# Window attention: zero-padded two-group layout for the low half of the keys, its move into the merge area, and the schedule of the last block's gated merge

A Trainium2 kernel in raw Bass, reviewed for correctness before it was run.

## The reference

~~~python
import jax, jax.numpy as jnp
from jax import lax
import numpy as np
D_MODEL = 1024
BATCH = 1
SEQ = 1024
DEPTH = 1
MEM_LEN = 256
EPS = 1e-6
CONV_WIDTH = 3
A_WIDTH = D_MODEL // 2
HEAD_DIM = 64
ATTN_WIDTH = D_MODEL // 2
N_Q_HEADS = ATTN_WIDTH // HEAD_DIM
N_KV_HEADS = N_Q_HEADS // 4
KV_WIDTH = N_KV_HEADS * HEAD_DIM
WINDOW = 128
BLOCK = 128
ROPE_THETA = 500000.0
ROT_DIM = HEAD_DIM // 4
MEM_HEADS = 4
MEM_HEAD_DIM = D_MODEL // 8
MEM_WIDTH = MEM_HEADS * MEM_HEAD_DIM
N_BRANCHES = 3
IN_SIZES = (A_WIDTH, A_WIDTH, A_WIDTH, A_WIDTH,
            ATTN_WIDTH, KV_WIDTH, KV_WIDTH, ATTN_WIDTH,
            MEM_WIDTH, MEM_WIDTH,
            N_BRANCHES * D_MODEL)
IN_WIDTH = sum(IN_SIZES)
kernel_name = "hybrid_gated_conv_swa_memxattn_block"
def rms_norm(x, g):
    xf = x.astype(jnp.float32)
    y = xf * lax.rsqrt(jnp.mean(xf * xf, axis=-1, keepdims=True) + EPS)
    return (y * g.astype(jnp.float32)).astype(x.dtype)
def partial_rope(t, pos):
    half = ROT_DIM // 2
    inv_freq = jnp.power(jnp.float32(ROPE_THETA), -jnp.arange(half, dtype=jnp.float32) * (2.0 / ROT_DIM))
    ang = pos.astype(jnp.float32)[:, None] * inv_freq[None, :]
    cos = jnp.cos(ang)[None, :, None, :]
    sin = jnp.sin(ang)[None, :, None, :]
    tr = t[..., :ROT_DIM].astype(jnp.float32)
    t1, t2 = tr[..., :half], tr[..., half:]
    rot = jnp.concatenate([t1 * cos - t2 * sin, t2 * cos + t1 * sin], axis=-1).astype(t.dtype)
    return jnp.concatenate([rot, t[..., ROT_DIM:]], axis=-1)
def short_gated_conv(b, c, u, w_conv):
    s = u.shape[1]
    cu = jnp.pad(c * u, ((0, 0), (1, 1), (0, 0)))
    y = cu[:, :s] * w_conv[0] + cu[:, 1:s + 1] * w_conv[1] + cu[:, 2:] * w_conv[2]
    return b * y
def window_attention_with_sink(q, k, v, sink):
    bsz, s, hq, dh = q.shape
    hkv = k.shape[2]
    grp = hq // hkv
    nb = s // BLOCK
    qb = q.reshape(bsz, nb, BLOCK, hkv, grp, dh)
    pad = ((0, 0), (BLOCK, BLOCK), (0, 0), (0, 0))
    kp = jnp.pad(k, pad).reshape(bsz, nb + 2, BLOCK, hkv, dh)
    vp = jnp.pad(v, pad).reshape(bsz, nb + 2, BLOCK, hkv, dh)
    kw = jnp.concatenate([kp[:, :nb], kp[:, 1:nb + 1], kp[:, 2:]], axis=2)
    vw = jnp.concatenate([vp[:, :nb], vp[:, 1:nb + 1], vp[:, 2:]], axis=2)
    qpos = jnp.arange(nb)[:, None] * BLOCK + jnp.arange(BLOCK)[None, :]
    kpos = (jnp.arange(nb)[:, None] - 1) * BLOCK + jnp.arange(3 * BLOCK)[None, :]
    valid = ((jnp.abs(qpos[:, :, None] - kpos[:, None, :]) <= WINDOW)
             & (kpos >= 0)[:, None, :] & (kpos < s)[:, None, :])
    scores = jnp.einsum('bnqhgd,bnkhd->bnhgqk', qb, kw,
                        preferred_element_type=jnp.float32) * (dh ** -0.5)
    scores = jnp.where(valid[None, :, None, None], scores, -jnp.inf)
    sink_l = sink.astype(jnp.float32).reshape(hkv, grp)[None, None, :, :, None, None]
    m = jnp.maximum(jnp.max(scores, axis=-1, keepdims=True), sink_l)
    p = jnp.exp(scores - m)
    p = p / (jnp.sum(p, axis=-1, keepdims=True) + jnp.exp(sink_l - m))
    out = jnp.einsum('bnhgqk,bnkhd->bnqhgd', p.astype(v.dtype), vw)
    return out.reshape(bsz, s, hq * dh)
def memory_cross_attention(q, mk, mv):
    dm = q.shape[-1]
    scores = jnp.einsum('bshd,bmhd->bhsm', q, mk,
                        preferred_element_type=jnp.float32) * (dm ** -0.5)
    p = jax.nn.softmax(scores, axis=-1)
    out = jnp.einsum('bhsm,bmhd->bshd', p.astype(mv.dtype), mv)
    return out.reshape(q.shape[0], q.shape[1], -1)
def hybrid_layer(x, mem, g_pre, w_in, w_conv, attn_sink, g_mem, w_mem_kv,
                 w_up_a, w_up_b, w_up_m, w_out, g_post):
    bsz, s, d = x.shape
    h = rms_norm(x, g_pre)
    proj = h @ w_in
    idx = list(np.cumsum(IN_SIZES)[:-1])
    (a_b, a_c, a_x, a_z, b_q, b_k, b_v, b_z, m_q, m_z, gate_logits) = jnp.split(proj, idx, axis=-1)
    ya = short_gated_conv(a_b, a_c, a_x, w_conv) * jax.nn.silu(a_z)
    ua = ya @ w_up_a
    pos = jnp.arange(s)
    q = partial_rope(b_q.reshape(bsz, s, N_Q_HEADS, HEAD_DIM), pos)
    k = partial_rope(b_k.reshape(bsz, s, N_KV_HEADS, HEAD_DIM), pos)
    v = b_v.reshape(bsz, s, N_KV_HEADS, HEAD_DIM)
    yb = window_attention_with_sink(q, k, v, attn_sink) * jax.nn.silu(b_z)
    ub = yb @ w_up_b
    mn = rms_norm(mem, g_mem)
    mkv = mn @ w_mem_kv
    mk, mv = jnp.split(mkv, 2, axis=-1)
    mlen = mem.shape[1]
    ym = memory_cross_attention(m_q.reshape(bsz, s, MEM_HEADS, MEM_HEAD_DIM),
                                mk.reshape(bsz, mlen, MEM_HEADS, MEM_HEAD_DIM),
                                mv.reshape(bsz, mlen, MEM_HEADS, MEM_HEAD_DIM)) * jax.nn.silu(m_z)
    um = ym @ w_up_m
    gates = jax.nn.sigmoid(gate_logits.astype(jnp.float32)).astype(x.dtype).reshape(bsz, s, N_BRANCHES, d)
    merged = gates[:, :, 0] * ua + gates[:, :, 1] * ub + gates[:, :, 2] * um
    out = merged @ w_out
    return x + rms_norm(out, g_post)
def setup_inputs(seed: int = 0) -> dict:
    key = jax.random.key(seed)
    ks = jax.random.split(key, 14)
    f32 = jnp.float32
    nrm = lambda k, shape, fan_in: jax.random.normal(k, shape, f32) * (fan_in ** -0.5)
    gain = lambda k, shape: 1.0 + 0.05 * jax.random.normal(k, shape, f32)
    return {
        "x": jax.random.normal(ks[0], (BATCH, SEQ, D_MODEL), f32),
        "mem": jax.random.normal(ks[1], (BATCH, MEM_LEN, D_MODEL), f32),
        "g_pre": gain(ks[2], (DEPTH, D_MODEL)),
        "w_in": nrm(ks[3], (DEPTH, D_MODEL, IN_WIDTH), D_MODEL),
        "w_conv": nrm(ks[4], (DEPTH, CONV_WIDTH, A_WIDTH), CONV_WIDTH),
        "attn_sink": 0.5 * jax.random.normal(ks[5], (DEPTH, N_Q_HEADS), f32),
        "g_mem": gain(ks[6], (DEPTH, D_MODEL)),
        "w_mem_kv": nrm(ks[7], (DEPTH, D_MODEL, 2 * MEM_WIDTH), D_MODEL),
        "w_up_a": nrm(ks[8], (DEPTH, A_WIDTH, D_MODEL), A_WIDTH),
        "w_up_b": nrm(ks[9], (DEPTH, ATTN_WIDTH, D_MODEL), ATTN_WIDTH),
        "w_up_m": nrm(ks[10], (DEPTH, MEM_WIDTH, D_MODEL), MEM_WIDTH),
        "w_out": nrm(ks[11], (DEPTH, D_MODEL, D_MODEL), D_MODEL),
        "g_post": gain(ks[12], (DEPTH, D_MODEL)),
    }
def reference(x, mem, g_pre, w_in, w_conv, attn_sink, g_mem, w_mem_kv,
              w_up_a, w_up_b, w_up_m, w_out, g_post):
    for l in range(DEPTH):
        x = hybrid_layer(x, mem, g_pre[l], w_in[l], w_conv[l], attn_sink[l], g_mem[l],
                         w_mem_kv[l], w_up_a[l], w_up_b[l], w_up_m[l], w_out[l], g_post[l])
    return x
_drawn_inputs = setup_inputs
def setup_inputs(seed=0):
    import zlib
    import numpy as np
    out = dict(_drawn_inputs(seed))
    spreads = {}
    factors = {'attn_sink': 64.0, 'g_mem': 8.0, 'w_up_b': 5.012}
    for name, (base, spread) in spreads.items():
        noise = np.random.default_rng([zlib.crc32(name.encode()), seed]).standard_normal(out[name].shape)
        drawn = base * np.exp(spread * noise) if base else spread * noise
        out[name] = __import__('jax').numpy.asarray(drawn.astype(out[name].dtype))
    for name, factor in factors.items():
        out[name] = (out[name] * factor).astype(out[name].dtype)
    return out
~~~

## The kernel before

This version passed the check below.

Parts that the change does not touch are left out, as marked.

~~~python
from contextlib import ExitStack, contextmanager
import numpy as np
import concourse.bass as bass
from concourse import mybir
P = 128
D = 1024
SEQ = 1024
KC = D // P
NB = SEQ // P
HALF = 512
AW = D // 2
AC = AW // P
HEAD = 64
GROUP = 4
HEADS = 8
MEM = 256
MHEADS = 4
WIN = 3 * P
EPS = 1e-6
ROPE_THETA = 500000.0
ROT = HEAD // 4
BANKS = (2, 0, 1)
F32 = mybir.dt.float32
F32R = mybir.dt.float32r
ALU = mybir.AluOpType
ACT = mybir.ActivationFunctionType
AX = mybir.AxisListType
T_QKV = 0
T_CONV = T_QKV + 2 + AC
T_MA = T_CONV + 4 * AC
T_ZB = T_MA + 2 * KC
T_MQ = T_ZB + AC
T_MEM = T_MQ + AC
T_MB = T_MEM + 2 * MHEADS
T_ZM = T_MB + 2 * KC
T_MM = T_ZM + AC
T_OUT = T_MM + 2 * KC
Q0, K0, V0, QZ0, P0, PT0, VW0 = 0, 4096, 5120, 6144, 7168, 8704, 10240
SIG0, KWL0, OS0, AREA_A = 11008, 12032, 12416, 12928
MK0, MV0, MX0, MNH0, MNL0 = 4096, 5120, 6144, 8192, 10240
MKL0, MPT0, MP0, MQH0, MQL0 = 6144, 7168, 8192, 9216, 9728
GP0, TO0 = 8192, 9216
QRAW0, SWAP0, COS0, SIN0, ROT0, VT0 = 0, 1024, 2048, 3072, 4096, 5120
CU0, TA0, CS0 = 2048, 4096, 5120
QL0, KWH0 = 6144, 7168
def await_count(eng, sem, count):
    if not (isinstance(count, int) and count == 0):
        eng.wait_ge(sem, count)
class Chain:
    def __init__(self, eng, sem):
        self.eng, self.sem, self.base, self.inside, self.turn = eng, sem, 0, 0, None
    def link(self, ins):
        self.inside += 1
        ins.then_inc(self.sem, 1)
        at = self.base + self.inside
        if self.turn is not None:
            i, first, per = self.turn
            at = (i - first) * per + at if first else i * per + at
        self.eng.wait_ge(self.sem, at)
    @contextmanager
    def loop(self, first, end, per):
        self.base, self.inside = self.base + self.inside, 0
        with self.eng.Fori(first, end) as i:
            self.turn = (i, first, per)
            yield i
        assert self.inside == per, (self.inside, per)
        self.base, self.inside, self.turn = self.base + per * (end - first), 0, None
def hybrid_layer(nc, x, mem, w8, wup, wmem, wout, g_pre, g_mem, g_post, w_conv, sink,
                 cos, sin, mask, ident_in, out):
    ctx = ExitStack()
    with ctx:
        def sb(name, shape, dt=F32):
            return ctx.enter_context(nc.sbuf_tensor(name, shape, dt))
        def psum(name, shape):
            return ctx.enter_context(nc.psum_tensor(name, shape, F32))
        def sem(name):
            return ctx.enter_context(nc.semaphore(name))
        h_hi = sb("h_hi", [P, KC, SEQ], F32R)
        h_lo = sb("h_lo", [P, KC, SEQ], F32R)
        y_hi = sb("y_hi", [P, AC, SEQ], F32R)
        y_lo = sb("y_lo", [P, AC, SEQ], F32R)
        def two_names(name, shape):
            with nc.sbuf_tensor(name, shape, F32) as as_f32:
                pass
            return as_f32, sb(name + "_r", shape, F32R)
        area_m, area_mr = two_names("area_m", [P, KC * SEQ])
        area_a, area_r = two_names("area_a", [P, AREA_A])
        units, units_r = two_names("units", [P, 3, 2, D])
        raw, w_hi, w_lo = units[:, 0, :, :], units_r[:, 1, :, :], units_r[:, 2, :, :]
        maskb = sb("maskb", [P, 5 * P])
        ident = sb("ident", [P, P])
        gpre = sb("gpre", [P, KC])
        gmem = sb("gmem", [P, KC])
        wconv = sb("wconv", [P, 3, AC])
        sinkb = sb("sinkb", [P, HEADS])
        st = sb("st", [P, 12, 8])
        merged = area_m[:, :].rearrange("p (k s) -> p k s", k=KC)
        qT = area_a[:, Q0:K0].rearrange("p (c s) -> p c s", c=AC)
        kT = area_a[:, K0:K0 + SEQ]
        vtok = area_a[:, V0:V0 + SEQ].rearrange("p (b d) -> p b d", b=NB)
        q_stack = area_r[:, QZ0:QZ0 + 2 * GROUP * P].rearrange("p (g h q) -> p g h q", g=2, h=GROUP)
        q_stack_f32 = q_stack.bitcast(F32)
        q_low = area_m[:, QL0:QL0 + GROUP * P].rearrange("p (h q) -> p h q", h=GROUP)
        k_hi = area_mr[:, KWH0:KWH0 + 2 * WIN].rearrange("p (g k) -> p g k", g=2)
        k_lo = area_r[:, KWL0:KWL0 + WIN]
        probs = area_a[:, P0:P0 + GROUP * WIN].rearrange("p (h k) -> p h k", h=GROUP)
        probsT_hi = area_r[:, PT0:PT0 + 3 * GROUP * P].rearrange("p (j n) -> p j n", j=3)
        probsT_lo = units_r[:, :, 1, AW:D]
        v_pair = area_r[:, VW0:VW0 + 3 * 2 * P].rearrange("p (j g d) -> p j g d", j=3, g=2)
        o_side = area_a[:, OS0:OS0 + HALF]
        sig = area_a[:, SIG0:SIG0 + SEQ]
        conv_c = area_m[:, CS0:CS0 + SEQ]
        conv_cu = area_m[:, CU0:CU0 + SEQ + 2]
        conv_t = area_m[:, TA0:TA0 + SEQ]
        q_raw = area_m[:, QRAW0:QRAW0 + SEQ]
        q_swap = area_m[:, SWAP0:SWAP0 + SEQ]
        cosb = area_m[:, COS0:COS0 + SEQ]
        sinb = area_m[:, SIN0:SIN0 + SEQ]
        rot_t = area_m[:, ROT0:ROT0 + SEQ]
        vT = area_m[:, VT0:VT0 + SEQ]
        mk_hi = area_r[:, MK0:MK0 + MHEADS * MEM].rearrange("p (h m) -> p h m", h=MHEADS)
        mk_lo = area_r[:, MKL0:MKL0 + MHEADS * MEM].rearrange("p (h m) -> p h m", h=MHEADS)
        mv = area_a[:, MV0:MV0 + 2 * AW].rearrange("p (b d) -> p b d", b=2)
        memx = area_a[:, MX0:MX0 + 2 * D].rearrange("p (b d) -> p b d", b=2)
        mn_hi = area_r[:, MNH0:MNH0 + KC * MEM].rearrange("p (k m) -> p k m", k=KC)
        mn_lo = area_r[:, MNL0:MNL0 + KC * MEM].rearrange("p (k m) -> p k m", k=KC)
        mprobs = area_a[:, MP0:MP0 + MHEADS * MEM].rearrange("p (h m) -> p h m", h=MHEADS)
        mprobsT = area_a[:, MPT0:MPT0 + 2 * MHEADS * P].rearrange("p (b h q) -> p b h q", b=2, h=MHEADS)
        mq_hi = area_r[:, MQH0:MQH0 + MHEADS * P].rearrange("p (h q) -> p h q", h=MHEADS)
        mq_lo = area_r[:, MQL0:MQL0 + MHEADS * P].rearrange("p (h q) -> p h q", h=MHEADS)
        wout_raw = area_a[:, 0:KC * D]
        gpostb = area_a[:, GP0:GP0 + D]
# ... lines 133 to 138 left out
        pm = psum("pm", [P, 2, SEQ])
        sa = psum("sa", [P, 3, HALF])
        pv = psum("pv", [P, HALF])
        x_landed = [sem(f"x_landed{b}") for b in range(NB)]
# ... lines 143 to 178 left out
        def _(sp):
# ... lines 180 to 200 left out
            def move_qk(i):
                sp.wait_ge(qk_staged, i + 1)
                for g in range(2):
                    own, other = slice(g * HEAD, (g + 1) * HEAD), slice((1 - g) * HEAD, (2 - g) * HEAD)
                    sp.dma_start(q_stack_f32[other, g, :, :], q_low[own, :, :]).then_inc(qk_moved, 16)
                    sp.dma_start(k_hi[other, g, :].bitcast(F32), k_hi[own, g, :].bitcast(F32)).then_inc(qk_moved, 16)
            move_qk(0)
            for i in range(2):
# ... lines 209 to 255 left out
            for half in range(2):
                sp.wait_ge(out_ready, NB + half)
                cols = slice(half * HALF, (half + 1) * HALF)
                sp.dma_start(out[SEQ - P:SEQ, cols], tout[:, 1, cols]).then_inc(stored[1], 16)
            sp.wait_ge(stored[0], 16 * (NB // 2))
# ... lines 261 to 279 left out
        def _(pe):
            def product(t_half, p, chunks, src_hi, src_lo, nth, first=0, last=None, ready=None):
                last = 2 * chunks if last is None else last
                if first == 0:
                    await_count(pe, drained[p], t_half)
                for step in range(first, last):
                    half, k = divmod(step, chunks)
                    if ready is not None:
                        ready(step)
                    if step == 0:
                        pe.wait_ge(hi_made, nth)
                        pe.wait_ge(lo_made, nth)
                    cols = slice(half * HALF, (half + 1) * HALF)
                    hi, lo = w_hi[:, p, k * P:(k + 1) * P], w_lo[:, p, k * P:(k + 1) * P]
                    pe.matmul(pm[:, p, cols], hi, src_hi[:, k, cols], start=(k == 0), stop=False)
# ... lines 295 to 298 left out
                    elif k == chunks - 1 and chunks == AC:
                        mm.then_inc(up_half_done, 1)
            def from_h(i, t0, q=0, first=0, last=None, ready=None):
                product((t0 + q) // 2 + i, q % 2, KC, h_hi, h_lo, 2 * i + (t0 + q + 1),
                        first, last, ready)
            def from_y(i, t0, first=0, last=None):
                product(t0 // 2 + i, 1, AC, y_hi, y_lo, 2 * i + (t0 + 2), first, last)
            spare = [sa[:, 0, :], sa[:, 1, :], sa[:, 2, :], pv[:, :]]
            def turn_x(n, pairs=(0, 1)):
                half, k = divmod(n, KC)
# ... lines 309 to 318 left out
                        pe.wait_ge(xs_made, pair + 1)
                        for n in range(4):
                            turn_x(n, (pair,))
                elif step + 3 < 2 * KC:
                    if step + 3 == KC:
                        pe.wait_ge(xs_made, 4)
                    turn_x(step + 3)
                pe.wait_ge(h_made, step + 1)
            pe.wait_ge(ident_landed, 32)
            for q in range(2 + AC):
                p = q % 2
                from_h(0, T_QKV, q, ready=turn_then_wait if q == 0 else None)
                if q == 2:
                    pe.wait_ge(drained[1], 1)
                    for n in range(2):
                        for b in range(4):
                            mm = pe.transpose(sa[:, n, b * P:(b + 1) * P],
                                              vT[:, (4 * n + b) * P:(4 * n + b + 1) * P], ident[:, :])
                        mm.then_inc(v_turned, 1)
            def conv_tile(j, q, first=0, last=None):
                product(2 * j + (T_CONV + q) // 2, q % 2, KC, h_hi, h_lo, 4 * j + (T_CONV + q + 1), first, last)
            with pe.Fori(0, AC - 1) as j:
                for q in range(4):
                    conv_tile(j, q)
            def scores(i, g):
                if g == 0:
                    pe.wait_ge(qk_moved, 64 * i + 64)
                own = slice(g * HEAD, (g + 1) * HEAD)
                for h in range(GROUP):
                    b = BANKS[h % 3]
                    if h < 3:
                        if isinstance(i, int) and i == g == 0:
                            pe.wait_ge(v_made, 2)
                        else:
                            pe.wait_ge(pt_lo_made, 6 * i + (3 * g + h - 2))
                    else:
                        pe.wait_ge(masked, 8 * i + (4 * g + 1))
                    pe.matmul(sa[:, b, 0:WIN], q_stack[:, g, h, :], k_hi[:, g, :], start=True, stop=False)
                    pe.matmul(sa[:, b, 0:WIN], q_stack[own, g, h, :], k_lo[own, :],
                              start=False, stop=True).then_inc(scored, 1)
            def turn_probs(i, g):
                pe.wait_ge(p_ready, 2 * i + (g + 1))
                for j, bank in enumerate(BANKS):
                    for h in range(GROUP):
                        mm = pe.transpose(sa[:, bank, h * P:(h + 1) * P], probs[:, h, j * P:(j + 1) * P], ident[:, :])
                    mm.then_inc(turned, 1)
            def values(i, g):
                if g == 0:
                    pe.wait_ge(v_staged, i + 1)
                await_count(pe, o_taken, 2 * i + g)
                blocks = {0: (0, 1), NB - 1: (1, 2)}.get(i, (0, 1, 2)) if isinstance(i, int) else (0, 1, 2)
                for j in blocks:
                    pe.wait_ge(pt_hi_made, 6 * i + (3 * g + j + 1))
                    pe.wait_ge(pt_lo_made, 6 * i + (3 * g + j + 1))
                    for n, pr in enumerate((probsT_hi, probsT_lo)):
                        mm = pe.matmul(pv[:, :], v_pair[:, j, g, :], pr[:, j, :], start=(j == blocks[0] and n == 0),
                                       stop=(j == blocks[-1] and n == 1))
                mm.then_inc(pv_done, 1)
            def merge_a(i, first=False):
                if not first:
                    scores(i, 0)
                    values(i - 1, 1)
                n = 13 if first else 10
                from_h(i, T_MA, 0, 0, n)
                turn_probs(i, 0)
                from_h(i, T_MA, 0, n, n + 2)
# ... lines 385 to 446 left out
            with pe.Fori(0, KC) as i:
# ... lines 448 to 450 left out
                for b in range(2):
                    pe.wait_ge((pt_hi_made, pt_lo_made)[b], i + 6 * NB)
                    for h in range(2 * b, 2 * b + 2):
                        for n, (q, k) in enumerate(((mq_hi, mk_hi), (mq_hi, mk_lo), (mq_lo, mk_hi))):
                            mm = pe.matmul(sa[:, b, (h % 2) * MEM:(h % 2 + 1) * MEM], q[:, h, :], k[:, h, :],
                                           start=(n == 0), stop=(n == 2))
                    mm.then_inc(mscored, 1)
                from_h(i, T_MB, 0, 3)
                pe.wait_ge(mp_ready, i + 1)
                for b in range(2):
                    for h in range(MHEADS):
                        mm = pe.transpose(sa[:, b, h * P:(h + 1) * P], mprobs[:, h, b * P:(b + 1) * P], ident[:, :])
                    mm.then_inc(mturned, 1)
                pe.wait_ge(y_ready, 2 * AC)
# ... lines 465 to 508 left out
        def _(act):
# ... lines 510 to 517 left out
            def high_of_h(n):
                half, k = divmod(n, KC)
                bank = [sa[:, 0, :], sa[:, 1, :], sa[:, 2, :], pv[:, :]][n % 4]
                act.wait_ge(x_turned, n + 1)
                nc.scalar.activation(h_hi[:, k, half * HALF:(half + 1) * HALF], bank, ACT.Identity,
# ... lines 523 to 548 left out
            for q in range(2 + AC):
# ... lines 550 to 568 left out
                if q == 2:
                    for n in range(2):
                        act.wait_ge(v_turned, n + 1)
                        nc.scalar.copy(vtok[:, 4 * n:4 * n + 4, :],
                                       sa[:, n, :].rearrange("p (b d) -> p b d", b=4)).then_inc(v_made, 1)
            def conv_tiles(j):
                act.wait_ge(tile_done, 4 * j + (T_CONV + 1))
# ... lines 576 to 590 left out
            def exps(i, g):
                act.wait_ge(nm_ready, 2 * i + (g + 1))
                nc.scalar.activation(st[:, 4, 4:8], st[:, 4, 0:4], ACT.Exp)
                for h in range(GROUP):
                    ins = nc.scalar.activation(probs[:, h, :], probs[:, h, :], ACT.Exp,
                                               bias=st[:, 3, h:h + 1], accum_out=st[:, 5, h:h + 1])
                ins.then_inc(exped, 1)
            def take_probs(i, g):
                await_count(act, pv_done, 2 * i + g)
                for j, bank in enumerate(BANKS):
                    act.wait_ge(turned, 6 * i + (3 * g + j + 1))
                    nc.scalar.activation(probsT_hi[:, j, :], sa[:, bank, :], ACT.Copy).then_inc(pt_hi_made, 1)
            def side(i, g):
                own, other = slice(g * HEAD, (g + 1) * HEAD), slice((1 - g) * HEAD, (2 - g) * HEAD)
                act.wait_ge(pv_done, 2 * i + (g + 1))
                await_count(act, o_taken, 2 * i + g)
                nc.scalar.copy(o_side[own, :], pv[other, :]).then_inc(o_sided, 1)
            def merge_a(i, more=True, first=False):
                if not first:
# ... lines 610 to 656 left out
            with act.Fori(0, KC) as i:
                act.wait_ge(mnm_ready, i + 1)
                for h in range(MHEADS):
                    ins = nc.scalar.activation(mprobs[:, h, :], sa[:, h // 2, (h % 2) * MEM:(h % 2 + 1) * MEM],
                                               ACT.Exp, bias=st[:, 3, h:h + 1], scale=float(P) ** -0.5,
                                               accum_out=st[:, 5, h:h + 1])
                ins.then_inc(mexped, 1)
                act.wait_ge(tile_done, 2 * i + (T_MB + 1))
                nc.scalar.activation(sig, pm[:, 0, :], ACT.Sigmoid).then_inc(drained[0], 1)
# ... lines 666 to 668 left out
                nc.scalar.copy(mprobsT[:, 0, :, :],
                               sa[:, 0, :].rearrange("p (h q) -> p h q", h=MHEADS)).then_inc(pt_hi_made, 1)
                act.wait_ge(tile_done, 2 * i + (T_MB + 2))
                split_next(1, i + (T_MB + 2) // 2)
# ... lines 673 to 693 left out
            def merged_high(p, at, k0=0, k1=KC):
                dst = mb_hi[:, (p * KC + k0) * P:(p * KC + k1) * P].rearrange("p (k q) -> p k q", k=k1 - k0)
                nc.scalar.activation(dst, merged[:, k0:k1, at], ACT.Copy).then_inc(mb_hi_made, 1)
            merged_high(0, slice(0, P), 0, KC - 1)
            wout_high(range(2))
            act.wait_ge(merged_done, 2 * KC)
            merged_high(0, slice(0, P), KC - 1)
            wout_high(range(2, 2 * KC))
            act.wait_ge(tile_done, T_OUT)
            merged_high(1, slice(P, 2 * P))
            def out_block(i, p, more, last=False):
                if last:
# ... lines 706 to 727 left out
        def _(dve):
            chain = Chain(dve, dve_chain)
            link = chain.link
            def inv_root(var, root, r, t):
                link(nc.vector.reciprocal(r, root))
                link(nc.vector.tensor_tensor(t, r, r, ALU.mult))
                link(nc.vector.tensor_tensor(t, t, var, ALU.mult))
                link(nc.vector.tensor_scalar(t, t, -0.5, 1.5, ALU.mult, ALU.add))
                link(nc.vector.tensor_tensor(r, r, t, ALU.mult))
            nc.vector.memset(st[:, :, :], 0.0).then_inc(st_cleared, 1)
            dve.wait_ge(st_cleared, 1)
            def scale_pair(pair):
                cols = slice(2 * pair, 2 * pair + 2)
                dve.wait_ge(ssq_act, 2 * pair + 2)
                nc.vector.tensor_scalar(st[:, 1, cols], st[:, 0, cols], 1.0 / D, EPS, ALU.mult,
# ... lines 743 to 746 left out
                for b in range(2 * pair, 2 * pair + 2):
                    ins = nc.vector.tensor_scalar(area_m[:, b * D:(b + 1) * D], area_m[:, b * D:(b + 1) * D],
                                                  st[:, 9, b:b + 1], None, ALU.mult)
                ins.then_inc(xs_made, 1)
            scale_pair(0)
            scale_pair(1)
            dve.wait_ge(ident_landed, 32)
            for n in range(2 * KC):
                half, k = divmod(n, KC)
                cols = slice(half * HALF, (half + 1) * HALF)
                bank = [sa[:, 0, :], sa[:, 1, :], sa[:, 2, :], pv[:, :]][n % 4]
                if n in (2, 4):
                    scale_pair(n // 2 + 1)
# ... lines 760 to 764 left out
            for n in range(1 + AC):
                dst = kT if n == 0 else qT[:, n - 1, :]
                dve.wait_ge(drained[0 if n == 0 else (n + 1) % 2], 1 if n == 0 else (n + 1) // 2 + 1)
                link(nc.vector.tensor_tensor(dst, q_raw, cosb, ALU.mult))
                dve.wait_ge(swapped, 64 * (n + 1))
                link(nc.vector.tensor_tensor(rot_t, q_swap, sinb, ALU.mult))
                nc.vector.tensor_tensor(dst, dst, rot_t, ALU.add).then_inc(roped, 1)
            dve.wait_ge(roped, 1 + AC)
            dve.wait_ge(small_landed, 64)
            nc.vector.memset(conv_cu[:, 0:1], 0.0)
            link(nc.vector.memset(conv_cu[:, SEQ + 1:SEQ + 2], 0.0))
            def tap_weight(j, tap):
                return wconv[:, tap, j:j + 1] if isinstance(j, int) else wconv[:, tap, bass.ds(j, 1)]
            def conv_tiles(j):
                dve.wait_ge(tile_done, 4 * j + (T_CONV + 2))
                dve.wait_ge(drained[0], 2 * j + (T_CONV // 2 + 1))
                nc.vector.tensor_tensor(conv_cu[:, 1:SEQ + 1], pm[:, 1, :], conv_c, ALU.mult).then_inc(drained[1], 1)
                dve.wait_ge(drained[1], 2 * j + (T_CONV // 2 + 1))
                link(nc.vector.tensor_scalar(conv_t, conv_cu[:, 0:SEQ], tap_weight(j, 0), None, ALU.mult))
                for tap in (1, 2):
                    link(nc.vector.scalar_tensor_tensor(out=conv_t, in0=conv_cu[:, tap:tap + SEQ],
                                                        scalar=tap_weight(j, tap), in1=conv_t,
                                                        op0=ALU.mult, op1=ALU.add))
                dve.wait_ge(tile_done, 4 * j + (T_CONV + 3))
                nc.vector.tensor_tensor(conv_t, pm[:, 0, :], conv_t, ALU.mult).then_inc(drained[0], 1)
            def conv_z(j):
                dve.wait_ge(sig_made, j + 1)
                dve.wait_ge(drained[0], 2 * j + (T_CONV // 2 + 2))
                nc.vector.tensor_tensor(sig, pm[:, 1, :], sig, ALU.mult).then_inc(drained[1], 1)
                dve.wait_ge(drained[1], 2 * j + (T_CONV // 2 + 2))
                nc.vector.tensor_tensor(sig, conv_t, sig, ALU.mult).then_inc(y_made, 1)
                dve.wait_ge(y_hi_made, j + 1)
                nc.vector.tensor_tensor(y_lo[:, j, :], sig, y_hi[:, j, :].bitcast(F32),
                                        ALU.subtract).then_inc(y_ready, 1)
                dve.wait_ge(y_ready, j + 1)
            with chain.loop(0, AC - 1, 3) as j:
                conv_tiles(j)
                conv_z(j)
            def stage_qk(i, at, window):
                await_count(dve, qk_moved, 64 * i)
                own = [slice(g * HEAD, (g + 1) * HEAD) for g in range(2)]
                for g in range(2):
                    nc.vector.tensor_copy(q_stack[own[g], g, :, :], qT[own[g], :, at])
                    ins = nc.vector.tensor_copy(k_hi[own[g], g, :], kT[own[g], window])
                link(ins)
                for g in range(2):
                    nc.vector.tensor_tensor(q_low[own[g], :, :], qT[own[g], :, at],
                                            q_stack_f32[own[g], g, :, :], ALU.subtract)
                    ins = nc.vector.tensor_tensor(k_lo[own[g], :], kT[own[g], window],
                                                  k_hi[own[g], g, :].bitcast(F32), ALU.subtract)
                ins.then_inc(qk_staged, 1)
            def softmax_head(i, g, mask_at):
                for h in range(GROUP):
                    dve.wait_ge(scored, 8 * i + (4 * g + h + 1))
                    nc.vector.memset(st[:, 11, GROUP * g + h:GROUP * g + h + 1], 0.0)
                    nc.vector.tensor_tensor_reduce(
                        out=probs[:, h, :], in0=sa[:, BANKS[h % 3], 0:WIN], in1=maskb[:, mask_at:mask_at + WIN],
                        scale=float(HEAD) ** -0.5, scalar=-3.0e38, op0=ALU.add, op1=ALU.max,
                        accum_out=st[:, 0, h:h + 1]).then_inc(masked, 1)
                dve.wait_ge(masked, 8 * i + (4 * g + 4))
                sinks = sinkb[:, GROUP * g:GROUP * g + GROUP]
                link(nc.vector.tensor_tensor(st[:, 1, 0:4], st[:, 0, 0:4], sinks, ALU.max))
                link(nc.vector.tensor_scalar(st[:, 3, 0:4], st[:, 1, 0:4], -1.0, None, ALU.mult))
                nc.vector.tensor_tensor(st[:, 4, 0:4], sinks, st[:, 3, 0:4], ALU.add).then_inc(nm_ready, 1)
            def softmax_tail(i, g):
                dve.wait_ge(exped, 2 * i + (g + 1))
                link(nc.vector.tensor_tensor(st[:, 5, 4:8], st[:, 5, 0:4], st[:, 4, 4:8], ALU.add))
                link(nc.vector.reciprocal(st[:, 6, 0:4], st[:, 5, 4:8]))
                for h in range(GROUP):
                    ins = nc.vector.tensor_scalar(probs[:, h, :], probs[:, h, :], st[:, 6, h:h + 1], None, ALU.mult)
                ins.then_inc(p_ready, 1)
            def take_probs(i, g):
                await_count(dve, pv_done, 2 * i + g)
                for j, bank in enumerate(BANKS):
                    dve.wait_ge(pt_hi_made, 6 * i + (3 * g + j + 1))
                    nc.vector.tensor_tensor(probsT_lo[:, j, :], sa[:, bank, :], probsT_hi[:, j, :].bitcast(F32),
                                            ALU.subtract).then_inc(pt_lo_made, 1)
            def take_output(i, g, at):
                own = slice(g * HEAD, (g + 1) * HEAD)
                dve.wait_ge(o_sided, 2 * i + (g + 1))
                nc.vector.tensor_tensor(qT[own, :, at], pv[own, :].rearrange("p (c q) -> p c q", c=AC),
                                        o_side[own, :].rearrange("p (c q) -> p c q", c=AC),
                                        ALU.add).then_inc(o_taken, 1)
            def merge_a(i, window, mask_at, before, here, after, after_keys=None):
                if before is not None:
                    take_output(i - 1, 1, before)
                cols = [slice(g * HEAD, (g + 1) * HEAD) for g in range(2)]
                for g in range(2):
                    ins = nc.vector.tensor_copy(v_pair[:, :, g, cols[g]], vtok[:, window, cols[g]])
                link(ins)
                for g in range(2):
                    ins = nc.vector.tensor_tensor(v_pair[:, :, g, cols[1 - g]], vtok[:, window, cols[g]],
                                                  v_pair[:, :, g, cols[g]].bitcast(F32), ALU.subtract)
                ins.then_inc(v_staged, 1)
                softmax_tail(i, 0)
                take_probs(i, 0)
                softmax_head(i, 1, mask_at)
                if after is not None:
                    stage_qk(i + 1, after, after_keys)
                softmax_tail(i, 1)
                take_output(i, 0, here)
                take_probs(i, 1)
            def gate_up_a(i):
                dve.wait_ge(tile_done, 2 * i + (T_MA + 2))
                dve.wait_ge(drained[0], i + (T_MA // 2 + 1))
                at = i if isinstance(i, int) else bass.ds(i, 1)
                nc.vector.tensor_tensor(merged[:, at, :], sig, pm[:, 1, :], ALU.mult).then_inc(drained[1], 1)
            LINKS_A = 10
            dve.wait_ge(v_made, 2)
            stage_qk(0, slice(0, P), slice(0, WIN))
            conv_tiles(AC - 1)
            softmax_head(0, 0, 2 * P)
            conv_z(AC - 1)
            merge_a(0, slice(0, 3), 2 * P, None, slice(0, P), slice(P, 2 * P), slice(0, WIN))
            with chain.loop(1, NB - 2, LINKS_A) as i:
                softmax_head(i, 0, P)
                gate_up_a(i - 1)
                merge_a(i, bass.ds(i - 1, 3), P, bass.ds((i - 1) * P, P), bass.ds(i * P, P), bass.ds((i + 1) * P, P),
                        bass.ds(i * P, WIN))
            softmax_head(NB - 2, 0, P)
            gate_up_a(NB - 3)
            merge_a(NB - 2, slice(NB - 3, NB), P, slice((NB - 3) * P, (NB - 2) * P), slice((NB - 2) * P, (NB - 1) * P),
                    slice((NB - 1) * P, SEQ),
                    slice(SEQ - WIN, SEQ))
            softmax_head(NB - 1, 0, 0)
            gate_up_a(NB - 2)
            merge_a(NB - 1, slice(NB - 3, NB), 0, slice((NB - 2) * P, (NB - 1) * P), slice((NB - 1) * P, SEQ), None)
            take_output(NB - 1, 1, slice((NB - 1) * P, SEQ))
            gate_up_a(NB - 1)
            dve.wait_ge(o_taken, 2 * NB)
            def gated(i, q, t0, n0):
# ... lines 896 to 909 left out
            for b in range(2):
                link(nc.vector.tensor_tensor_reduce(out=area_a[:, MNH0 + b * D:MNH0 + (b + 1) * D],
                                                    in0=memx[:, b, :], in1=memx[:, b, :], scale=1.0, scalar=0.0,
                                                    op0=ALU.mult, op1=ALU.add, accum_out=st[:, 0, b:b + 1]))
# ... lines 914 to 917 left out
            for b in range(2):
                ins = nc.vector.tensor_scalar(memx[:, b, :], memx[:, b, :], st[:, 9, b:b + 1], None, ALU.mult)
            ins.then_inc(memx_ready, 1)
            def take_mq(q):
                dve.wait_ge(tile_done, T_MQ + q + 1)
# ... lines 923 to 925 left out
            for n in range(4):
                dve.wait_ge(mem_turned, n + 1)
                bank = [sa[:, 0, :], sa[:, 1, :], sa[:, 2, :], pv[:, :]][n]
                for kk in range(2):
                    k, part = 2 * n + kk, bank[:, kk * MEM:(kk + 1) * MEM]
                    link(nc.vector.tensor_scalar(mn_hi[:, k, :], part, gmem[:, k:k + 1], None, ALU.mult))
                    ins = nc.vector.scalar_tensor_tensor(out=mn_lo[:, k, :], in0=part, scalar=gmem[:, k:k + 1],
                                                         in1=mn_hi[:, k, :].bitcast(F32), op0=ALU.mult,
                                                         op1=ALU.subtract)
                ins.then_inc(mn_made, 1)
            def memory_low(n):
                width = AW if n == T_MB + 1 - T_MEM else D
# ... lines 938 to 954 left out
            def stage_mq(at):
                link(nc.vector.tensor_copy(mq_hi, qT[:, :, at]))
                nc.vector.tensor_tensor(mq_lo, qT[:, :, at], mq_hi.bitcast(F32), ALU.subtract).then_inc(mq_staged, 1)
            def merge_in(i, t0, n0):
# ... lines 959 to 963 left out
                nc.vector.tensor_tensor(merged[:, at, :], merged[:, at, :], sig, ALU.add).then_inc(merged_done, 1)
            def merge_b(i, here, after):
                for b in range(2):
                    dve.wait_ge(mscored, 2 * i + (b + 1))
                    link(nc.vector.tensor_reduce(st[:, 0, 2 * b:2 * b + 2],
                                                 sa[:, b, :].rearrange("p (h m) -> p h m", h=2), AX.X, ALU.max))
                nc.vector.tensor_scalar(st[:, 3, 0:4], st[:, 0, 0:4], -float(P) ** -0.5, None,
                                        ALU.mult).then_inc(mnm_ready, 1)
                if after is not None:
                    stage_mq(after)
                dve.wait_ge(mexped, i + 1)
                link(nc.vector.reciprocal(st[:, 6, 0:4], st[:, 5, 0:4]))
                for h in range(MHEADS):
                    ins = nc.vector.tensor_scalar(mprobs[:, h, :], mprobs[:, h, :], st[:, 6, h:h + 1], None, ALU.mult)
                ins.then_inc(mp_ready, 1)
                dve.wait_ge(mturned, 2 * i + 2)
                dve.wait_ge(pv_done, i + 2 * NB)
                nc.vector.tensor_copy(mprobsT[:, 1, :, :],
                                      sa[:, 1, :].rearrange("p (h q) -> p h q", h=MHEADS)).then_inc(pt_lo_made, 1)
                merge_in(i, T_MB, 0)
                dve.wait_ge(pv_done, i + (2 * NB + 1))
                nc.vector.tensor_copy(qT[:, :, here], pv[:, :].rearrange("p (h q) -> p h q", h=MHEADS)).then_inc(o_taken, 1)
            LINKS_B = 4
            stage_mq(slice(0, P))
            memory_low(2 * MHEADS + 1)
            with chain.loop(0, NB - 1, LINKS_B) as i:
                merge_b(i, bass.ds(i * P, P), bass.ds((i + 1) * P, P))
            merge_b(NB - 1, slice((NB - 1) * P, SEQ), None)
            dve.wait_ge(o_taken, 3 * NB)
            dve.wait_ge(merged_done, KC)
# ... lines 994 to 1004 left out
            def merged_low(p, at, nth, k0=0, k1=KC):
                cols = slice((p * KC + k0) * P, (p * KC + k1) * P)
                dve.wait_ge(mb_hi_made, nth)
                nc.vector.tensor_tensor(mb_lo[:, cols].rearrange("p (k q) -> p k q", k=k1 - k0), merged[:, k0:k1, at],
                                        mb_hi[:, cols].bitcast(F32).rearrange("p (k q) -> p k q", k=k1 - k0),
                                        ALU.subtract).then_inc(mb_lo_made, 1)
            def last_merge(half):
                cols = slice(half * HALF, (half + 1) * HALF)
                if half == 0:
                    dve.wait_ge(up_half_done, 3 * KC)
                    link(nc.vector.tensor_tensor(sig[:, cols], sig[:, cols], pm[:, 1, cols], ALU.mult))
                else:
                    dve.wait_ge(tile_done, T_OUT)
# ... lines 1018 to 1021 left out
            dve.wait_ge(drained[0], T_OUT // 2)
            merged_low(0, slice(0, P), 1, 0, KC - 1)
            last_merge(0)
            wout_low(range(1))
# ... lines 1026 to 1082 left out
def kernel(x, mem, g_pre, w_in, w_conv, attn_sink, g_mem, w_mem_kv, w_up_a, w_up_b, w_up_m, w_out, g_post):
# ... lines 1084 to 1116 left out
    ins = [nc.dram_tensor(f"in_{n}", a.shape, F32, kind="ExternalInput").ap() for n, a in arrays.items()]
    out = nc.dram_tensor("out_0", (SEQ, D), F32, kind="ExternalOutput").ap()
# ... lines 1119 to 1122 left out
~~~

## The change

The low-part score matmul should use all 128 partitions, like the high-part one, instead of a 64-partition slice. `k_lo` therefore gets one plane per KV group; the half that does not belong to the group is zeroed once, so the low query rows stacked there contribute nothing. The wider buffer moves from `area_a` into the tail of `area_m`, and `area_a` shrinks by 384 columns. Since the buffer now overlaps merged chunk 6, the gated merge of that chunk is placed after the last block's second group of scores.

~~~diff
--- before.py
+++ after.py
@@ -35,15 +35,15 @@
 T_ZM = T_MB + 2 * KC
 T_MM = T_ZM + AC
 T_OUT = T_MM + 2 * KC
 Q0, K0, V0, QZ0, P0, PT0, VW0 = 0, 4096, 5120, 6144, 7168, 8704, 10240
-SIG0, KWL0, OS0, AREA_A = 11008, 12032, 12416, 12928
+SIG0, OS0, AREA_A = 11008, 12032, 12544
 MK0, MV0, MX0, MNH0, MNL0 = 4096, 5120, 6144, 8192, 10240
 MKL0, MPT0, MP0, MQH0, MQL0 = 6144, 7168, 8192, 9216, 9728
 GP0, TO0 = 8192, 9216
 QRAW0, SWAP0, COS0, SIN0, ROT0, VT0 = 0, 1024, 2048, 3072, 4096, 5120
 CU0, TA0, CS0 = 2048, 4096, 5120
-QL0, KWH0 = 6144, 7168
+QL0, KWL0, KWH0 = 6144, 6656, 7424
 def await_count(eng, sem, count):
     if not (isinstance(count, int) and count == 0):
         eng.wait_ge(sem, count)
 class Chain:
@@ -101,9 +101,9 @@
         q_stack = area_r[:, QZ0:QZ0 + 2 * GROUP * P].rearrange("p (g h q) -> p g h q", g=2, h=GROUP)
         q_stack_f32 = q_stack.bitcast(F32)
         q_low = area_m[:, QL0:QL0 + GROUP * P].rearrange("p (h q) -> p h q", h=GROUP)
         k_hi = area_mr[:, KWH0:KWH0 + 2 * WIN].rearrange("p (g k) -> p g k", g=2)
-        k_lo = area_r[:, KWL0:KWL0 + WIN]
+        k_lo = area_mr[:, KWL0:KWL0 + 2 * WIN].rearrange("p (g k) -> p g k", g=2)
         probs = area_a[:, P0:P0 + GROUP * WIN].rearrange("p (h k) -> p h k", h=GROUP)
         probsT_hi = area_r[:, PT0:PT0 + 3 * GROUP * P].rearrange("p (j n) -> p j n", j=3)
         probsT_lo = units_r[:, :, 1, AW:D]
         v_pair = area_r[:, VW0:VW0 + 3 * 2 * P].rearrange("p (j g d) -> p j g d", j=3, g=2)
@@ -342,9 +342,8 @@
                     conv_tile(j, q)
             def scores(i, g):
                 if g == 0:
                     pe.wait_ge(qk_moved, 64 * i + 64)
-                own = slice(g * HEAD, (g + 1) * HEAD)
                 for h in range(GROUP):
                     b = BANKS[h % 3]
                     if h < 3:
                         if isinstance(i, int) and i == g == 0:
@@ -353,9 +352,9 @@
                             pe.wait_ge(pt_lo_made, 6 * i + (3 * g + h - 2))
                     else:
                         pe.wait_ge(masked, 8 * i + (4 * g + 1))
                     pe.matmul(sa[:, b, 0:WIN], q_stack[:, g, h, :], k_hi[:, g, :], start=True, stop=False)
-                    pe.matmul(sa[:, b, 0:WIN], q_stack[own, g, h, :], k_lo[own, :],
+                    pe.matmul(sa[:, b, 0:WIN], q_stack[:, g, h, :], k_lo[:, g, :],
                               start=False, stop=True).then_inc(scored, 1)
             def turn_probs(i, g):
                 pe.wait_ge(p_ready, 2 * i + (g + 1))
                 for j, bank in enumerate(BANKS):
@@ -799,8 +798,10 @@
                 dve.wait_ge(y_ready, j + 1)
             with chain.loop(0, AC - 1, 3) as j:
                 conv_tiles(j)
                 conv_z(j)
+            nc.vector.memset(k_lo[HEAD:P, 0, :].bitcast(F32), 0.0)
+            link(nc.vector.memset(k_lo[0:HEAD, 1, :].bitcast(F32), 0.0))
             def stage_qk(i, at, window):
                 await_count(dve, qk_moved, 64 * i)
                 own = [slice(g * HEAD, (g + 1) * HEAD) for g in range(2)]
                 for g in range(2):
@@ -809,9 +810,9 @@
                 link(ins)
                 for g in range(2):
                     nc.vector.tensor_tensor(q_low[own[g], :, :], qT[own[g], :, at],
                                             q_stack_f32[own[g], g, :, :], ALU.subtract)
-                    ins = nc.vector.tensor_tensor(k_lo[own[g], :], kT[own[g], window],
+                    ins = nc.vector.tensor_tensor(k_lo[own[g], g, :], kT[own[g], window],
                                                   k_hi[own[g], g, :].bitcast(F32), ALU.subtract)
                 ins.then_inc(qk_staged, 1)
             def softmax_head(i, g, mask_at):
                 for h in range(GROUP):
@@ -858,8 +859,10 @@
                 ins.then_inc(v_staged, 1)
                 softmax_tail(i, 0)
                 take_probs(i, 0)
                 softmax_head(i, 1, mask_at)
+                if after is None:
+                    gate_up_a(NB - 2)
                 if after is not None:
                     stage_qk(i + 1, after, after_keys)
                 softmax_tail(i, 1)
                 take_output(i, 0, here)
~~~

## The check

The check is the build for the chip, then a run in the instruction-level simulator with its race detector on. The run must end, and the outputs must be finite and agree with the reference within bounds. The ways it can end:

A. it passes
B. a data race: two accesses to the same memory (SBUF, PSUM or DRAM) that nothing orders, a PSUM bank conflict among them
C. a semaphore race: a wait that different increments can meet, or an increment or clear that is not ordered with a wait and can change what the wait sees
D. deadlock or hang: instructions wait on each other for ever, whether the build finds the cycle, the simulator stops, or the run times out
E. NaN or inf turns up in an output or on the way
F. wrong values: finite, but they differ from the reference by more than the check allows
G. a read of memory that was never written or still holds another tile's data, or an access out of bounds
H. the build refuses the kernel: no space, an operand or instruction that the hardware rules do not allow, or a check of the builder such as low-precision accumulation
I. the chip stops the program with an error

## The review, before the run

**Layout.** In `area_m` (8192 columns), `q_low` is 6144..6656, `k_lo` 6656..7424 and `k_hi` 7424..8192, so they are disjoint and fit exactly. The convolution buffers end at 6144. In `area_a`, `o_side` is 12032..12544, equal to the new `AREA_A`. Safe.

**Zeros and dtype.** The two memsets cover partitions 64..127 of plane 0 and 0..63 of plane 1. `stage_qk` writes only `k_lo[own[g], g, :]`, so the zeros survive. PE reads after `qk_moved`, which follows `qk_staged`, a later DVE increment. The sum is q_hi·k_lo + q_low·0, as before. Safe.

**Chain counts.** The new `link` is outside any loop, so its count goes into `base`. `LINKS_A` stays 10. Safe.

**`k_lo` reuse.** `stage_qk(i + 1)` follows `softmax_head(i, 1, ...)`, which has waited for all 8 scores of block i. Trips through `gate_up_a(5)` write only below 6144. Safe.

**Chunk 6.** `gate_up_a(6)` writes 6144..7168. That covers all of `k_lo` plane 0 and columns 0..127 of plane 1 (7040..7168). This explains the new call in `merge_a`, after `softmax_head(i, 1, mask_at)`.

The old call is still there, however: `softmax_head(NB - 1, 0, 0)` is followed by `gate_up_a(NB - 2)`, and no hunk touches that line. DVE now runs `gate_up_a(6)` twice.

**First call.** It clobbers part of plane 1 before `scores(7, 1)`. PE is ordered after it by `pt_lo_made` >= 43. The damaged columns are key block 5, more than 128 positions from block 7's queries, and `values` skips that block for NB-1. The damage is finite and masked, so probably harmless.

**Second call: operands.** Its waits, `tile_done` >= T_MA+14 and `drained[0]` >= T_MA/2+7, were already met by the first call, so they hold nothing back. It reads `sig` and both banks of `pm[:, 1, :]` again.

PE's `from_y(7)` writes that same PSUM after `await_count(pe, drained[p], t_half)` with t_half = T_MA/2+7. The first call's increment already gives that value, so PE is released without regard to the second read.

The remaining order depends on lines left out of PE's `merge_a`. `from_h` has 16 steps and `from_y` 8. The visible split is 10 steps before `turn_probs(i, 0)` and 2 after. A matching split for group 1 would start `from_y` before `turn_probs(7, 1)`, whose `p_ready` wait is the one that would order PE after the second call. That leaves a DVE read and PE writes on the same banks unordered. The Trainium skill's PSUM page treats such overlap on one bank and quadrant as a collision. ACT's next `sig` write may be loose in the same way.

**Second call: count.** `drained[1]` is one too high from here on. Tile T_ZB+1 needs `drained[1]` >= T_ZB/2 = T_MA/2+8. That should mean `gate_up_a(7)` has read `pm[:, 1, :]`, but the duplicate already supplies the eighth increment. PE may overwrite the banks before that read. So even if `from_y(7)` happens to be ordered, the next p=1 tile loses its protection, and every later `drained[1]` wait passes one increment early.

**Other outcomes.** Extra increments on a `wait_ge` cannot deadlock. If ACT also increments `drained[1]` for the following tiles, its increments and DVE's could become unordered, which would be a semaphore race where different increments can meet a wait, but later than the PSUM conflict. Wrong values need the timing to go wrong as well: if the second read comes before `from_y(7)` and before ACT's next `sig` write, it only recomputes the same product.

**Least trusted place.** The retained `gate_up_a(NB - 2)` together with the new one in `merge_a`: two reads of `pm[:, 1, :]` and two increments of `drained[1]` for one tile.

A 4%, B 74%, C 10%, D 2%, E 1%, F 6%, G 1%, H 1%, I 1%.

Forecast: B.

## The result

The version read memory that it had not written, or went out of bounds.

~~~text
RuntimeError: Attempt to read data for sbuf tensor area_m_r (id: 11) accessed memory that's potentially conflicting with
  - area_m (line 83, 
~~~

## The repair

A later version passed the same check. Against the failing version:

~~~diff
--- before.py
+++ after.py
@@ -884,19 +884,18 @@
                 gate_up_a(i - 1)
                 merge_a(i, bass.ds(i - 1, 3), P, bass.ds((i - 1) * P, P), bass.ds(i * P, P), bass.ds((i + 1) * P, P),
                         bass.ds(i * P, WIN))
             softmax_head(NB - 2, 0, P)
             gate_up_a(NB - 3)
             merge_a(NB - 2, slice(NB - 3, NB), P, slice((NB - 3) * P, (NB - 2) * P), slice((NB - 2) * P, (NB - 1) * P),
                     slice((NB - 1) * P, SEQ),
                     slice(SEQ - WIN, SEQ))
             softmax_head(NB - 1, 0, 0)
-            gate_up_a(NB - 2)
             merge_a(NB - 1, slice(NB - 3, NB), 0, slice((NB - 2) * P, (NB - 1) * P), slice((NB - 1) * P, SEQ), None)
             take_output(NB - 1, 1, slice((NB - 1) * P, SEQ))
             gate_up_a(NB - 1)
             dve.wait_ge(o_taken, 2 * NB)
             def gated(i, q, t0, n0):
                 p = q
                 dve.wait_ge(sig_made, 2 * i + (n0 + q + 1))
                 nc.vector.tensor_tensor(sig, pm[:, p, :], sig, ALU.mult).then_inc(drained[p], 1)
                 dve.wait_ge(drained[p], i + ((t0 + q) // 2 + 1))
~~~

## Why

**The fault.** The new layout puts `k_lo` on bytes that the gated merge of chunk 6 also writes, and one early call of that merge was left in place.

From `QL0, KWL0, KWH0 = 6144, 6656, 7424`, the two planes of `k_lo` are columns 6656..7040 and 7040..7424. `gate_up_a(6)` writes `merged[:, 6, :]`, which is columns 6144..7168. That covers all of plane 0 and the first 128 columns of plane 1, 7040..7168. Before the change `k_lo` lay in `area_a` and `k_hi` began at 7168, so chunk 6 touched neither.

The two accesses go through different tensors. `merged` is a view of `area_m`, while `k_lo` is a view of `area_mr`. `two_names` makes the second tensor over the same memory with the name `area_m_r`.

**Order of events, block 7.**
1. DVE finishes `softmax_head(NB - 1, 0, 0)`. It has waited for `scored` up to 8·7+4 = 60, so plane 0 is no longer needed.
2. DVE runs the retained `gate_up_a(NB - 2)`. Columns 7040..7168 now belong to `area_m`.
3. DVE enters `merge_a(7, ...)`. The first step of `take_probs(7, 0)` raises `pt_lo_made` to 6·7+1 = 43.
4. That releases the first matmuls of `scores(7, 1)`, whose wait is 6·7+(3+0-2) = 43. The high-part matmul reads `k_hi` plane 1 at 7808..8192, which is untouched. The low-part matmul reads `k_lo[:, 1, :]`, whose first 128 columns were last written through `area_m`.

This is the message: a read of `area_m_r` meets memory conflicting with `area_m`. It is not a race. The write and the read are ordered, and the read comes after the write.

The new call under `if after is None:` stands after `softmax_head(i, 1, mask_at)`. That step waits for `scored` up to 64, so all the scores of block 7 are done by then. The second execution therefore lies behind the refused read and cannot have caused it.

**The repair.** It deletes one line, `gate_up_a(NB - 2)` before the last `merge_a`. Chunk 6 is then written only after the last read of `k_lo`. This cures the fault, because no foreign write to `k_lo` is left between its own writes and its last read. Deleting the call also removes the duplicate read of `pm[:, 1, :]` and the extra increment of `drained[1]`. Whether those would have failed on their own is not run, since the simulator stopped earlier.

The rest of the change is unaltered in the passing version: the zeroing memsets, the two-plane writes in `stage_qk`, the full-height low matmul and the smaller `area_a`. None of these is faulty by itself. The placement of `k_lo` creates the overlap, but with only the later call it is safe.

**Not settled.** The message is cut off and names no instruction. That the read is the low matmul of `scores(7, 1)` follows from the arithmetic, and from the later version passing with only that line removed.

## On a chip

Nothing shown says that the chip tracks which tensor name wrote a byte, so the matmul would most likely just read merged values as low key parts. By the code these are keys of block 5, at least 129 positions from block 7's queries, and `values` skips that block, so the scores should be masked away; the mask's contents are left out above, and no chip run is shown. The duplicate call's early count on `drained[1]` could do separate harm to PSUM data, but that is not run.

## The review in hindsight

The review found the exact overlap and the exact order: "It clobbers part of plane 1 before `scores(7, 1)`. PE is ordered after it by `pt_lo_made` >= 43." It then closed the point with "The damage is finite and masked, so probably harmless."

That step judged the bytes by their effect on the output. It did not ask whether the read itself would be accepted. `two_names` gives the region two tensors; the write goes through `area_m` and the read through `area_mr`, and the simulator refuses a read of bytes that still belong to another tensor. Both names stand in the code. Yet G got 1%.

The forecast B rested on the second call, and its place in the order was not compared with the first suspect. The second call follows `softmax_head(i, 1, mask_at)`, which waits for the very scores that read the overwritten columns. No trouble from the duplicate could come first.

The place given the least trust held the right line, and the repair deletes it. The review named the line and the overlap, judged that overlap harmless, and chose another letter.

## What to carry to other kernels

When a buffer moves into memory that another tensor also writes, list every write to those columns through the other name and check that each is ordered before the buffer's first write or after its last read. If a call is added at a later point to respect the new lifetime, check that the old call is gone. Bytes that cannot affect the result can still stop the run when they are read through a name that did not write them. Where two suspicions remain, order them by the waits: the one that the other waits for is reached first in the run.
